# A change to a kernel

A Trainium2 kernel in raw Bass. Each change is traced through the code before it is run; then its result is given, and at the end why.

## The inputs

From the reference program:

~~~python
D_MODEL = 1024
BATCH = 1
SEQ = 256
DEPTH = 2
DEC_BATCH = 8
DEC_SEQ = 1
PAST_LEN = 2048
PAGE_SIZE = 128
D_A = D_MODEL // 2
H_A = 4
DK_A = D_A // H_A
DV_A = D_A // H_A
D_B = D_MODEL // 2
NB_B = 4
BS_B = D_B // NB_B
CONV_W = 4
RG_C = 8.0
H_C = 4
D_C = D_MODEL // 2
DK_C_TOT = D_MODEL // 4
DK_C = DK_C_TOT // H_C
DV_C = D_C // H_C
GATE_RANK = 16
GLA_TAU = 16.0
CHUNK = 64
FFN_DIM = 2816
N_SUB = 3
EPS = 1e-6
IN_SPLITS = (D_A, D_A, D_A, D_A, D_B, D_B, DK_C_TOT, DK_C_TOT, D_C, D_C, GATE_RANK, D_MODEL, D_MODEL, D_MODEL)
N_IN = sum(IN_SPLITS)
kernel_name = 'hybrid_hgrn2_rglru_gla_macaron_adaln_step'
_drawn_inputs = setup_inputs
def setup_inputs(seed: int = 0) -> dict:
    key = jax.random.key(seed)
    ks = iter(jax.random.split(key, 40))
    nrm = lambda shape, s: s * jax.random.normal(next(ks), shape, jnp.float32)
    a0 = jax.random.uniform(next(ks), (DEPTH, D_B), jnp.float32, minval=0.9, maxval=0.999)
    return {
        'x_prompt': nrm((BATCH, SEQ, D_MODEL), 1.0),
        'x_sample': nrm((DEC_BATCH, DEC_SEQ, D_MODEL), 1.0),
        'c_prompt': nrm((BATCH, D_MODEL), 1.0),
        'c_sample': nrm((DEC_BATCH, D_MODEL), 1.0),
        'state_hgrn': nrm((DEPTH, DEC_BATCH, H_A, DK_A, DV_A), 1.0),
        'state_conv': nrm((DEPTH, DEC_BATCH, CONV_W - 1, D_B), 1.0),
        'state_rglru': nrm((DEPTH, DEC_BATCH, D_B), 0.5),
        'state_gla': nrm((DEPTH, DEC_BATCH, H_C, DK_C, DV_C), 1.0),
        'w_ada': nrm((DEPTH, D_MODEL, N_SUB * 3 * D_MODEL), D_MODEL ** -0.5),
        'b_ada': nrm((DEPTH, N_SUB * 3 * D_MODEL), 0.02),
        'norm_gain': 1.0 + nrm((DEPTH, N_SUB, D_MODEL), 0.02),
        'w_ffn_in': nrm((DEPTH, 2, D_MODEL, 2 * FFN_DIM), D_MODEL ** -0.5),
        'w_ffn_out': nrm((DEPTH, 2, FFN_DIM, D_MODEL), FFN_DIM ** -0.5),
        'w_in': nrm((DEPTH, D_MODEL, N_IN), D_MODEL ** -0.5),
        'hgrn_lb_logits': nrm((DEPTH, D_A), 0.1),
        'hgrn_norm': 1.0 + nrm((DEPTH, DV_A), 0.02),
        'conv_w': nrm((DEPTH, CONV_W, D_B), CONV_W ** -0.5),
        'conv_b': nrm((DEPTH, D_B), 0.02),
        'rg_wa': nrm((DEPTH, NB_B, BS_B, BS_B), BS_B ** -0.5),
        'rg_ba': nrm((DEPTH, D_B), 0.02),
        'rg_wx': nrm((DEPTH, NB_B, BS_B, BS_B), BS_B ** -0.5),
        'rg_bx': nrm((DEPTH, D_B), 0.02),
        'rg_lambda': jnp.log(a0) - jnp.log1p(-a0),
        'gla_w_alpha': nrm((DEPTH, GATE_RANK, DK_C_TOT), GATE_RANK ** -0.5),
        'gla_b_alpha': nrm((DEPTH, DK_C_TOT), 0.02),
        'gla_norm': 1.0 + nrm((DEPTH, DV_C), 0.02),
        'w_br_a': nrm((DEPTH, D_A, D_MODEL), D_A ** -0.5),
        'w_br_b': nrm((DEPTH, D_B, D_MODEL), D_B ** -0.5),
        'w_br_c': nrm((DEPTH, D_C, D_MODEL), D_C ** -0.5),
        'w_out': nrm((DEPTH, D_MODEL, D_MODEL), D_MODEL ** -0.5),
        'final_norm': 1.0 + nrm((D_MODEL,), 0.02),
    }
def setup_inputs(seed=0):
    import zlib
    import numpy as np
    out = dict(_drawn_inputs(seed))
    spreads = {}
    factors = {'hgrn_norm': 4.955,
     'conv_b': 2.745,
     'rg_ba': 8.0,
     'rg_bx': 7.784,
     'gla_b_alpha': 4.283,
     'gla_norm': 5.151,
     'final_norm': 2.765}
    for name, (base, spread) in spreads.items():
        noise = np.random.default_rng([zlib.crc32(name.encode()), seed]).standard_normal(out[name].shape)
        drawn = base * np.exp(spread * noise) if base else spread * noise
        out[name] = __import__('jax').numpy.asarray(drawn.astype(out[name].dtype))
    for name, factor in factors.items():
        out[name] = (out[name] * factor).astype(out[name].dtype)
    return out
~~~

## The kernel

This version passes the check below. Parts that the changes do not touch are left out, as marked.

~~~python
import concourse.bass as bass
from concourse import mybir
from contextlib import ExitStack
F = mybir.dt.float32
FR = mybir.dt.float32r
I32 = mybir.dt.int32
ACT = mybir.ActivationFunctionType
ALU = mybir.AluOpType
P = 128
D = 1024
KT = D // P
T, NB = 256, 8
NT = T + NB
# ... lines 14 to 21 left out
UW = NT + 10
HY, HM = 8, 8
# ... lines 24 to 36 left out
def plan_ada():
    for l in range(NL):
        for stage, places, blocks in (
# ... lines 40 to 45 left out
            for n, place in enumerate(places[:2 * len(blocks)]):
# ... lines 47 to 61 left out
LOAD_AT = {load: c for c, load in enumerate(LOADS)}
# ... lines 63 to 131 left out
assert len(MIX) == U_MIX
COLS = dict(f=C_AF, q=C_AQ, i=C_AI, cq=C_CQ, ck=C_CK, cv=C_CV, bx=C_BX, bg=C_BG, cg=C_CG, ag=C_AG,
            ma=C_MA, mb=C_MB, mc=C_MC)
BY_ACT = {"bg", "wa", "wx", "ma", "mb", "mc", "i", "cq", "ck", "cv"}
def mixer_groups():
    out = []
    for u, (kind, what, j) in enumerate(MIX):
        e = "A" if what in BY_ACT else "V"
        if kind in ("in", "out"):
            out.append((e, what, j, u))
        elif kind == "rg":
            out += [(e, what, n, u) for n in range(4)]
        elif kind == "br":
            out += [(e, "br" + what, 2 * j + n, u) for n in range(2)]
        out += [("V", "so", i, u) for i in (4, 5) if AT["so"][i] == u]
        out += [("V", "kv", i, u) for i in range(6) if AT["kv"][i] == u]
    return out
MG = mixer_groups()
GI = {(what, j): n for n, (_, what, j, _) in enumerate(MG)}
def early(l, f):
    return HY if (l, f) != (0, 0) else 0
EV, G_BASE = "", {}
for _l in range(NL):
    for _stage in ("in0", "out0", "mix", "in1", "out1"):
        G_BASE[(_l, _stage)] = len(EV)
        if _stage == "mix":
            EV += "".join(g[0] for g in MG)
        elif _stage in ("out0", "out1"):
            EV += "V" * KT
        else:
            _e = early(_l, int(_stage[2]))
            EV += "V" * _e + "AV" * (FT - _e // 2)
def ev_count(e, g):
# ... lines 165 to 170 stand in the diff
          fnorm=68, bada=76, low=148, oml=152, nsp=156, nsp2=160)
NPAR = 164
LEVELS = [0, 1, 2, 4, 8, 16, 32, 64, 128]
PE_LV = {'A': (17, 20, 24, 28, 31, 33, 38, 43, 45), 'C': (24, 30, 34, 37, 41, 43, 48, 50, 54)}
RG_AT = {'tanh': 22,
         'gate': 27,
         'exp': 26,
         'square': 28,
         'scaled': 30,
         'root': 29,
         'u': 32,
         'scan': 32,
         'y': 35,
         'high': 37,
         'low': 37}
BATCHES = [("A", 0), ("A", 1), ("A", 2), ("A", 3), ("C", 0), ("C", 1)]
def trunk(nc, x_prompt, x_sample, c_prompt, c_sample, state_hgrn, state_conv, state_rglru, state_gla,
          w_ada, b_ada, norm_gain, w_ffn_in, w_ffn_out, w_in, hgrn_lb_logits, hgrn_norm, conv_w,
          conv_b, rg_wa, rg_ba, rg_wx, rg_bx, rg_lambda, gla_w_alpha, gla_b_alpha, gla_norm, w_br_a,
          w_br_b, w_br_c, w_out, final_norm, y_p, y_s, hg_p, hg_s, cv_p, cv_s, rl_p, rl_s, gl_p, gl_s):
    ctx = ExitStack()
    with ctx:
        def sem(name):
            return ctx.enter_context(nc.semaphore(name))
        def sb(name, shape, dt=F, c=ctx):
            return c.enter_context(nc.sbuf_tensor(name, shape, dt))
        raw = sb("raw", [P, RAW, UC])
        whi = sb("whi", [P, SLOTS, UC], FR)
        wlo = sb("wlo", [P, SLOTS, UC], FR)
        x = sb("x", [P, KT, NT])
        hH = sb("hH", [P, KT, NT], FR)
        hL = sb("hL", [P, KT, NT], FR)
        tmp = sb("tmp", [P, KT, NT])
        mod = sb("mod", [P, 72, 9])
        Gs = sb("Gs", [P, KT, 9])
# ... lines 206 to 215 left out
        us = sb("us", [P, KT, NB])
# ... lines 217 to 252 left out
        with ExitStack() as cu:
            uH = sb("uH", [P, KT, UW], FR, c=cu)
            uL = sb("uL", [P, KT, UW], FR, c=cu)
        with ExitStack() as cf:
            uf = sb("uf", [P, KT, NT], c=cf)
        zH = sb("zH", [P, 4, NT], FR, c=c2)
        zL = sb("zL", [P, 4, NT], FR, c=c2)
        qA, kA = sb("qA", [P, 4, NT], c=c2), sb("kA", [P, 4, NT], c=c2)
        ca = sb("ca", [P, NT], c=c2)
        B, Q, K = {"A": bA, "C": bC}, {"A": qA, "C": qC}, {"A": kA, "C": kC}
        YH = {"a": yH[:, 0:4], "b": yH[:, 4:8], "c": zH[:, 0:4]}
        YL = {"a": yL[:, 0:4], "b": yL[:, 4:8], "c": zL[:, 0:4]}
        flat = lambda t_: t_[:, :, :].rearrange("p k t -> p (k t)")
        O = {"A": Q["A"], "C": V["C"]}
        VT = {"A": VTA, "C": flat(V["A"])[:, 0:D].rearrange("p (t n) -> p t n", t=2)}
        KTT = {"A": flat(K["A"])[:, 0:D].rearrange("p (t n) -> p t n", t=2),
               "C": flat(K["C"])[:, 0:512].rearrange("p (t n) -> p t n", t=2)}
        both_c = X["C"][:, :, :, :].rearrange("p a k t -> p (a k t)")
        stF = {"A": both_c[:, 0:512].rearrange("p (h v) -> p h v", h=H),
               "C": both_c[:, 512:1024].rearrange("p (h v) -> p h v", h=H)}
        vblk = [X["A"][:, 0].rearrange("p k t -> p (k t)")[:, n * 512:(n + 1) * 512] for n in range(2)]
        DEC = {"A": X["A"][:, 1, :, 0:T], "C": X["C"][:, 1, :, 0:T]}
        crow, hrow = X["A"][0:24, 0, 0:2].rearrange("p k t -> p (k t)"), X["A"][0:NB, 1, 0:2].rearrange("p k t -> p (k t)")
        gate_c = [sg[:, 0], sg[:, 1], X["A"][:, 1, 2], X["A"][:, 1, 3], XB[:, 0], XB[:, 1], XB[:, 2], XB[:, 3]]
        BK = [ctx.enter_context(nc.psum_tensor(f"bank{i}", [P, 512], F)) for i in range(8)]
        AUX = BK[4:]
        landed = [sem(f"landed{i}") for i in range(RAW)]
        first_in = [sem(f"first_in{i}") for i in range(FIRST // 4)]
        hi_done = sem("hi_done")
        lo_done = sem("lo_done")
        unit_done = sem("unit_done")
        evac = {"A": sem("evac_act"), "V": sem("evac_dve")}
        PER = {}
        S = {}
        def event(name, per=1):
            S[name], PER[name] = sem(name), per
        for name, per in (
# ... lines 290 to 296 stand in the diff
                ("ca_mm", 1), ("ca_done", 1), ("C_alpha", 1), ("C_z", 1), ("A_abs", 1), ("A_ln", 1), ("A_ls", 1), ("A_f", 1), ("A_ek", 1), ("A_k", 1),
                ("C_abs", 1), ("C_ln", 1), ("C_ls", 1), ("C_f", 1),
                ("A_up", 9), ("A_mm", 9), ("A_sc", 9), ("C_up", 9), ("C_mm", 9), ("C_sc", 9),
                ("A_vT", 1), ("A_vTe", 1), ("C_vT", 2), ("C_vTe", 2), ("A_qs", 1), ("C_qs", 1),
                ("A_sT", 1), ("A_sTe", 1), ("C_sT", 1), ("C_sTe", 1), ("rg_u", 1),
                ("conv", 1), ("conv_hi", 1), ("conv_lo", 1), ("rg_mm", 6), ("rg_arg", 1), ("rg_tanh", 1), ("rg_nt", 1),
                ("rg_sqrt", 1), ("yb", 1), ("yb_hi", 1), ("yb_lo", 1), ("tailT", 1), ("tail_evac", 1), ("xb_free", 1),
                ("A_o", 1), ("A_oe", 1), ("C_o", 1), ("C_oe", 1),
                ("A_kT", 1), ("A_kTe", 1), ("C_kT", 1), ("C_kTe", 1),
                ("A_S", 1), ("A_Se", 1), ("C_S", 1), ("C_Se", 1),
                ("vblk", 4), ("kv", 6), ("st_f", 6), ("st_new", 6), ("so", 6), ("so_T", 6), ("soe", 6),
                ("A_sq", 1), ("A_w", 1), ("A_ms", 1), ("A_root", 1), ("A_rec", 1), ("A_spread", 2), ("A_y", 2), ("A_hi", 1),
                ("A_lo", 1), ("C_sq", 1), ("C_w", 1), ("C_ms", 1), ("C_root", 1), ("C_rec", 1), ("C_spread", 2), ("C_y", 2),
                ("C_hi", 1), ("C_lo", 1),
                ("br_sum", 16), ("g_tanh", 12), ("m_hi", 8), ("m_low", 6), ("m_lo", 2)):
            event(name, per)
        st_in = [sem(f"st_in{i}") for i in range(2)]
        st_out = [sem(f"st_out{i}") for i in range(2)]
        fin_out = sem("fin_out")
        stored = sem("stored")
        direct = sem("direct")
        rows_in = sem("rows_in")
        set_mask = sem("set_mask")
        alpha_in = sem("alpha_in")
        dve_seq = sem("dve_seq")
        act_seq = sem("act_seq")
        set_load = [sem(f"set_load{i}") for i in range(3)]
        set_pool, set_pe, set_dve, set_act = (sem(n) for n in ("set_pool", "set_pe", "set_dve", "set_act"))
        fin_dve, fin_act, fin_pe, y_out = (sem(n) for n in ("fin_dve", "fin_act", "fin_pe", "y_out"))
        def wait(eng, name, L, i=0):
            eng.wait_ge(S[name], L * PER[name] + i + 1)
        def bc(ap, shape):
            return ap.broadcast_to(shape)
# ... lines 330 to 353 left out
        def split_hi(act, n):
# ... lines 355 to 359 left out
            nc.scalar.activation(whi[:, s, 0:w], raw[:, r, 0:w], ACT.Copy).then_inc(hi_done, 1)
        def split_lo(dve, n):
# ... lines 362 to 365 left out
            nc.vector.tensor_tensor(wlo[:, s, 0:w], raw[:, r, 0:w], whi[:, s, 0:w].bitcast(F),
                                    ALU.subtract).then_inc(lo_done, 1)
# ... lines 368 to 413 left out
        N_ROWS = sum(len(r) for r in row_src) + NL
        block = ctx.enter_context(nc.Block())
        @block.sync
        def _(sp):
            r3 = lambda ap, k: ap.rearrange("p (k n) -> p k n", k=k)
            def ada_load(n):
                l, k = ADA_BLOCKS[n // 8]
                kt = n % 8
                src = w_ada[l, kt * P:(kt + 1) * P, k * D:(k + 1) * D]
# ... lines 423 to 474 left out
            for n, (t, half) in enumerate(((0, 1), (1, 1))):
# ... lines 476 to 481 left out
        def _(pe):
# ... lines 483 to 499 left out
            def ada_units(n0, count):
                for n in range(n0, n0 + count):
                    b, kt = n // 8, n % 8
                    ps = ada_bank(b)
                    if kt == 0 and ADA_BEFORE[b] is not None:
# ... lines 505 to 512 left out
                    for j in range(4):
                        last = mm(ps[32 * j:32 * j + 32, 0:256].rearrange("p (b i) -> p b i", i=32),
                                  cst[:, kt], src[:, j], start=(kt == 0), stop=(kt == KT - 1))
# ... lines 516 to 525 left out
                if k == KT - 1:
                    last.then_inc(S["ms_done"], 1)
            def add_final_squares(k):
                wait(pe, "sq_ready", NL, k)
                last = mm(AUX[3][:, 0:NT], ones[:, 0:P], tmp[:, k], start=(k == 0), stop=(k == KT - 1))
                if k == KT - 1:
                    last.then_inc(S["ms_done"], 1)
            def spread_root(L, sub):
                wait(pe, "rec_q", L, sub)
                for j in range(4):
                    last = mm(AUX[3][:, 128 + NT // 4 * j:128 + NT // 4 * (j + 1)], bc(ident[:, 32 * j:32 * j + 1], [P, P]),
                              rq[:, :], start=True, stop=True)
                last.then_inc(S["spread_q"], 1)
            def keep_warm(n):
                for _ in range(n):
                    mm(AUX[2][:, 0:T], ones[:, 0:P], ones[:, :], start=True, stop=True)
            def ffn(L, f):
                si, so = f"in{f}", f"out{f}"
                first = early(L, f)
                if f == 1:
                    wait(pe, "tail_evac", L)
                    wait(pe, "ada_turned", 0, ADA_BLOCKS.index((L, 7)))
                for k in range(U_IN):
                    n = unit(L, si, k)
                    unit_ready(pe, n)
                    b = (k + 3 * f) % 4
                    if k >= 4:
                        group_done(pe, L, si, k - 4)
                    elif f == 1 and b < 3:
                        group_done(pe, L, "mix", last_on_bank(b))
                    elif f == 0 and L:
                        group_done(pe, L - 1, "out1", 4 + (b + 1) % 4)
                    for kt in range(KT):
# ... lines 559 to 565 stand in the diff
                                    add_squares(L, 2, KT - 2)
                                add_squares(L, 2 * f, KT - 1)
                            if k == 1 and kt == 4:
                                spread_root(L, 2 * f)
                            continue
                        if (L, f, k) == (0, 0, 0):
                            pe.wait_ge(set_dve, 3 + KT + 1 + kt + 1)
                        elif k == first and kt % 2 == 0:
                            wait(pe, "h_lo", L, f * 8 + kt // 2)
                        last = mm3(BK[b][:, 0:NT], n % SLOTS, kt * P, hH[:, kt], hL[:, kt], kt == 0, kt == KT - 1)
                    last.then_inc(unit_done, 1)
                    ada_group(L, si, k)
                for k in range(U_OUT):
                    n = unit(L, so, k)
                    t, part = k // 3, k % 3
                    unit_ready(pe, n)
                    if k < 3:
                        wait(pe, "hid_lo", L, f * FT + (7, 15, FT - 1)[k])
                    if part == 0:
                        group_done(pe, L, *((so, t - 4) if t >= 4 else (si, U_IN - 4 + t)))
                    for i in range(OUT_K[part]):
                        kt = part * 8 + i
                        last = mm3(in_bank(f, t)[:, 0:NT], n % SLOTS, i * P, hidH[:, kt], hidL[:, kt],
                                   kt == 0, kt == FT - 1)
                    last.then_inc(unit_done, 1)
                    if part == 1 and t in (4, 7) and (L, f) == (NL - 1, 1):
                        for i in range(t - 4 if t == 4 else 4, min(t, KT - 1)):
                            final_T(i)
                        for i in range(t - 4 if t == 4 else 4, min(t, KT - 1)):
                            add_final_squares(i)
                    elif part == 1 and t == 7:
                        for i in range(KT - 1):
                            add_squares(L, 2 * f + 1, i)
# ... lines 599 to 607 left out
            def ca_sums(L):
                pe.wait_ge(alpha_in, (L + 1) * 80)
                for j in range(4):
                    for kt in (2 * j, 2 * j + 1):
                        last = mm(AUX[3][32 * j:32 * j + 32, 0:NT], wca[:, kt, :], tmp[:, kt], start=(kt % 2 == 0),
                                  stop=(kt % 2 == 1))
# ... lines 614 to 624 left out
            def level(L, br, li):
# ... lines 626 to 638 left out
                for tile in range(2):
                    if m == 128 and tile == 1:
                        continue
                    for h in range(H):
                        rows_ = slice(0, P) if br == "A" else slice(64 * (h % 2), 64 * (h % 2) + 64)
# ... lines 644 to 662 left out
            def sample_T(L, br):
# ... lines 664 to 666 left out
                for p_ in range(2):
                    for g in range(4):
                        rows_ = slice(0, P) if br == "A" else slice(64 * (g // 2), 64 * (g // 2) + 64)
# ... lines 670 to 707 left out
            def sample_kv(L, i, bank):
# ... lines 709 to 718 left out
                for g in range(2 * (j % 2), 2 * (j % 2) + 2) if br == "A" else range(4):
                    r_ = slice(32 * g, 32 * g + 32)
                    o_ = slice(0, P) if br == "A" else slice(64 * (g // 2), 64 * (g // 2) + 64)
# ... lines 722 to 727 left out
            def sample_o(L, i, bank):
# ... lines 729 to 734 left out
                for e in range(1 if br == "A" else 2):
                    rows_ = slice(0, P) if br == "A" else slice(64 * e, 64 * e + 64)
# ... lines 737 to 741 left out
            def head_ms(L, br):
                wait(pe, br + "_sq", L)
                base = 0 if br == "A" else 2
                for h in range(H):
                    last = mm(AUX[base][32 * h:32 * h + 32, 0:NT], ones[:, 0:32], X["A"][:, 0, h], start=True, stop=True)
                last.then_inc(S[br + "_ms"], 1)
            def head_spread(L, br, pair):
                base = 0 if br == "A" else 2
                if pair == 0:
                    wait(pe, br + "_rec", L)
                    wait(pe, "soe", L, 5)
                else:
                    wait(pe, br + "_y", L, 0)
                for e in range(2):
                    r_ = 32 * (2 * pair + e)
                    last = mm(AUX[base + e][:, 0:NT], bc(ident[r_:r_ + 32, r_:r_ + 1], [32, P]),
                              X["A"][r_:r_ + 32, 1, 0], start=True, stop=True)
                last.then_inc(S[br + "_spread"], 1)
            def mixer(L):
                g = [0]
                def take_bank():
                    if g[0] < 3:
                        group_done(pe, L, "out0", 4 + g[0])
                    if g[0] >= 3:
                        group_done(pe, L, "mix", g[0] - 3)
                    g[0] += 1
                    return BK[(g[0] - 1) % 3]
                for u, (kind, what, j) in enumerate(MIX):
                    n = unit(L, "mix", u)
                    s = n % SLOTS
                    unit_ready(pe, n)
                    if kind == "in":
                        ps = take_bank()
# ... lines 775 to 781 stand in the diff
                                if u == 1 and k == 4:
                                    spread_root(L, 1)
                                continue
                            if u == HM and k % 2 == 0:
                                wait(pe, "h_lo", L, 4 + k // 2)
                            last = mm3(ps[:, 0:NT], s, k * P, hH[:, k], hL[:, k], k == 0, k == KT - 1)
                    elif kind == "rg":
                        wait(pe, "conv_lo", L)
                        for n in range(4):
                            last = mm3(take_bank()[:, 0:NT], s, n * P, zH[:, n], zL[:, n], True, True)
                            if n < 3:
                                last.then_inc(S["rg_mm"], 1)
                    elif kind == "br":
                        wait(pe, {"a": "A_lo", "b": "yb_lo", "c": "C_lo"}[what], L)
                        for n in range(2):
                            ps = take_bank()[:, 0:NT]
                            for k in range(4):
                                last = mm3(ps, s, k * 256 + n * P, YH[what][:, k], YL[what][:, k], k == 0, k == 3)
                    elif j == 0:
                        unit_ready(pe, n + 1)
                        two = [take_bank()[:, 0:NT] for _ in range(2)]
                        for i, ks_ in ((0, range(6)), (1, range(6)), (0, (6, 7))):
                            for k in ks_:
                                if k < 6:
                                    wait(pe, "m_low", L, k)
                                else:
                                    wait(pe, "m_lo", L, k - 6)
                                last = mm3(two[i], (n + i) % SLOTS, k * P, yH[:, k], yL[:, k], k == 0, k == KT - 1)
                    else:
                        ps = two[1] if j == 1 else take_bank()[:, 0:NT]
                        for k in range(6 if j == 1 else 0, KT):
                            last = mm3(ps, s, k * P, yH[:, k], yL[:, k], k == 0, k == KT - 1)
                    last.then_inc(unit_done, 1)
# ... lines 815 to 908 left out
        def _(pool):
# ... lines 910 to 935 left out
            for k in range(1, 7):
                pm_(g.tensor_tensor(mask[:, k, :], mask[:, k, :], mask[:, k + 1, :], ALU.subtract))
# ... lines 938 to 968 left out
            def mixer(L):
                lx = slice(L, L + 1)
# ... lines 971 to 979 left out
                wait(pool, "x_ready", L, 2 * KT - 1)
# ... lines 981 to 1004 left out
                for n in range(6):
                    wait(pool, "m_hi", L, n)
                    g.tensor_tensor(yL[:, n], tmp[:, n], yH[:, n].bitcast(F), ALU.subtract).then_inc(S["m_low"], 1)
# ... lines 1008 to 1020 left out
        def _(act):
            def a(out, in_, func, **k):
                return nc.scalar.activation(out, in_, func, **k)
# ... lines 1024 to 1032 left out
            for k in range(KT):
                if k == 0:
                    wait(act, "x_ready", 0, KT - 1)
# ... lines 1036 to 1046 left out
                act.wait_ge(act_seq, seq[0])
            def square(L, i):
                wait(act, "x_ready", L, i)
                a(tmp[:, i % KT], x[:, i % KT], ACT.Square).then_inc(S["sq_ready"], 1)
            def load_sqrt(L):
                a(scrap[:, :], epst[:, :], ACT.Sqrt)
            def root(L, sub):
                wait(act, "ms_done", L, sub)
                a(rq[:, :], AUX[3][:, 0:NT // 4], ACT.Sqrt, bias=epst[:, 0:1], scale=1.0 / D).then_inc(S["root_q"], 1)
            def root_copy(L, sub):
                wait(act, "spread_q", L, sub)
                a(rstd[:, 0, 0:NT], AUX[3][:, 128:128 + NT], ACT.Copy).then_inc(S["root_done"], 1)
            def norm_pair(L, sub, p_):
                if p_ == 0:
                    wait(act, "G_ready", L, sub)
                wait(act, "xn_ready", L, sub * 4 + p_)
                for k in range(2 * p_, 2 * p_ + 2):
                    last = a(tmp[:, k, 0:T], tmp[:, k, 0:T], ACT.Identity, scale=Gs[:, k, 0:1],
                             bias=mod[:, sub * 24 + k, 0:1])
                last.then_inc(S["h_p"], 1)
            def high(L, sub, p_):
                wait(act, "h_p", L, sub * 4 + p_)
                if p_ == 0:
                    wait(act, "h_s", L, sub)
                a(hH[:, 2 * p_:2 * p_ + 2], tmp[:, 2 * p_:2 * p_ + 2], ACT.Copy).then_inc(S["h_hi"], 1)
            def apply_norm(L, sub):
                for p_ in range(4):
                    norm_pair(L, sub, p_)
                    if p_ >= 1:
                        high(L, sub, p_ - 1)
                high(L, sub, 3)
            def shift_high(l, sub):
                wait(act, "mod_ready", 0, ADA_BLOCKS.index((l, 3 * sub)))
# ... lines 1080 to 1088 stand in the diff
                if f == 1:
                    act.wait_ge(stored, (L + 1) * 64)
                    act.wait_ge(fin_out, (L + 1) * 32)
                if not first:
                    a(scrap[:, :], epst[:, :], ACT.Silu)
                for k in range(U_IN):
                    n, pair = unit(L, si, k), k // 2
                    if k < first:
                        split_hi(act, n + LOOK)
                        if k == 0:
                            root(L, sub)
                            continue
                        if k == 1:
                            root_copy(L, sub)
                            nc.scalar.preload_act_table_set("silu_and_others")
                        if k % 2 == 1:
                            te = early_tile(k - 1)
                            wait(act, "te_s", e, pair)
                            a(te[:, 0:T], te[:, 0:T], ACT.Silu, bias=te[:, NT:NT + 1])
                            a(te[:, T:NT], te[:, T:NT], ACT.Silu).then_inc(S["sil_done"], 1)
                        if 1 <= k < 5:
                            norm_pair(L, sub, k - 1)
                        if 2 <= k < 6:
                            high(L, sub, k - 2)
                        if k % 2 == 0 or k == first - 1:
                            p_ = (k - 1) // 2
                            wait(act, "hid_f", e, p_)
                            a(hidH[:, p_], hid[:, p_ % 2, 0:NT], ACT.Copy).then_inc(S["hid_hi"], 1)
                    elif k % 2 == 0:
                        unit_used(act, n)
                        a(sil[:, pair % 2, 0:NT], in_bank(f, k)[:, 0:NT], ACT.Silu).then_inc(evac["A"], 1)
                        split_hi(act, n + LOOK)
                    else:
                        split_hi(act, n + LOOK)
                        group_done(act, L, si, k)
                        a(hidH[:, pair], hid[:, pair % 2, 0:NT], ACT.Copy).then_inc(S["hid_hi"], 1)
# ... lines 1125 to 1144 left out
            def final_scaled(k):
                c = PC["fnorm"] + k
                a(uf[:, k], x[:, k], ACT.Copy, scale=par_all[:, 0, c:c + 1]).then_inc(fin_act, 1)
            def mixer(L):
                z, x0, x1, kk = B["A"], X["A"][:, 0], X["A"][:, 1], K["A"]
                EVAC = {
                    "i": (ACT.Copy, lambda j: V["A"][:, j]),
                    "cq": (ACT.Copy, lambda j: Q["C"][:, j]), "ck": (ACT.Copy, lambda j: K["C"][:, j]),
                    "cv": (ACT.Copy, lambda j: V["C"][:, j]),
# ... lines 1154 to 1158 left out
                for u, (kind, what, j) in enumerate(MIX):
# ... lines 1160 to 1175 left out
                    for n, (e, w, t, ug) in enumerate(MG):
# ... lines 1177 to 1193 left out
                        kw = dict(scale=0.5) if fn == ACT.Tanh else dict(scale=64.0 ** -0.5) if w == "cq" else {}
# ... lines 1195 to 1198 left out
                    if what in ("q", "cg", "ag"):
# ... lines 1200 to 1203 left out
                        a(dst[:, j], BK[GI[(what, j)] % 3][:, 0:NT], ACT.Tanh, scale=0.5)\
                            .then_inc(S["g_tanh"], 1)
                    if u == AT["ca"] + 1:
                        wait(act, "ca_mm", L)
                        a(ca[:, :], AUX[3][:, 0:NT], ACT.Copy).then_inc(S["ca_done"], 1)
                        for t in range(4):
                            wait(act, "fb", L, 4 + t)
                            wait(act, "fb_s", L, 4 + t)
                            a(tmp[:, t], XB[:, t], ACT.Identity, scale=par_all[:, L, PC["convw"] + 12 + t:PC["convw"] + 13 + t],
                              bias=par_all[:, L, PC["convb"] + t:PC["convb"] + t + 1]).then_inc(S["conv_base"], 1)
                    for br, w_ in (("A", 512), ("C", 256)):
                        if u == AT[br + "_kT"] + 1:
                            wait(act, br + "_kT", L)
                            for t in range(2):
                                last = a(KTT[br][:, t], AUX[(0 if br == "A" else 2) + t][:, 0:w_], ACT.Copy)
                            last.then_inc(S[br + "_kTe"], 1)
                    for i in range(6):
                        br, j_ = BATCHES[i]
                        if u == AT["st"][i]:
                            act.wait_ge(st_in[i % 2], L * 64 + st_in_count(i))
                            wait(act, br + "_f", L)
                            for b in range(NB):
                                last = a(st[:, i % 2, b], st[:, i % 2, b], ACT.Copy, scale=B[br][:, j_, T + b:T + b + 1])
# ... lines 1227 to 1236 left out
                    if u == EARLY_AT["A_f"]:
                        own(L)
                        for h in range(H):
                            oml, low_ = (par_all[:, L, PC[n_] + h:PC[n_] + h + 1] for n_ in ("oml", "low"))
                            last = a(z[:, h], x0[:, h], ACT.Identity, scale=oml, bias=low_)
# ... lines 1242 to 1249 left out
                    if u == EARLY_AT["C_f"]:
                        wait(act, "C_ls", L)
                        a(B["C"][:, :, :], X["C"][:, 0], ACT.Exp, scale=1.0 / 16.0).then_inc(S["C_f"], 1)
# ... lines 1253 to 1255 left out
                    if u == EARLY_AT["conv_hi"]:
                        wait(act, "conv", L)
                        a(zH[:, :], tmp[:, 0:4], ACT.Copy).then_inc(S["conv_hi"], 1)
                    if u == AT["A_vT"] + 1:
                        wait(act, "A_vT", L)
                        for t in range(2):
                            last = a(VT["A"][:, t], AUX[t][:, :], ACT.Copy)
                        last.then_inc(S["A_vTe"], 1)
                    if u == AT["A_sT"] + 1:
                        wait(act, "A_sT", L)
                        a(kvT["A"][:, :, :].rearrange("p j n -> p (j n)"), AUX[2][:, :], ACT.Copy).then_inc(S["A_sTe"], 1)
                    if u == AT["C_sT"] + 1:
                        wait(act, "C_sT", L)
                        a(kvT["C"][:, :, :].rearrange("p j n -> p (j n)"), AUX[1][:, 0:384], ACT.Copy).then_inc(S["C_sTe"], 1)
                    for t in range(2):
                        if u == AT["C_vT"][t] + 1:
                            wait(act, "C_vT", L, t)
                            a(VT["C"][:, t], AUX[1][:, :], ACT.Copy).then_inc(S["C_vTe"], 1)
                    if u == RG_AT["tanh"]:
                        evacuated(act, L, "wa", 3)
                        for jj in range(4):
                            c, c2_ = PC["nsp"] + jj, PC["nsp2"] + jj
                            A_(a(GT["A"][:, jj], tmp[:, 4 + jj], ACT.Tanh, scale=par_all[:, L, c:c + 1], bias=par_all[:, L, c:c + 1]))
                    if u == RG_AT["exp"]:
                        own(L)
                        for jj in range(4):
                            c, c2_ = PC["nsp"] + jj, PC["nsp2"] + jj
                            last = a(tmp[:, 4 + jj], tmp[:, 4 + jj], ACT.Exp, scale=par_all[:, L, c2_:c2_ + 1],
# ... lines 1284 to 1288 left out
                    if u == RG_AT["high"]:
                        wait(act, "yb", L)
                        a(yH[:, 4:8], XB[:, 4:8], ACT.Copy).then_inc(S["yb_hi"], 1)
                    O_SCALE = {"A": 0.5, "C": 1.0}
                    for br in "AC":
                        base = 0 if br == "A" else 2
                        if u == AT[br + "_out"] + 1:
                            wait(act, br + "_o", L)
                            for t in range(2):
                                last = a(O[br][:, 2 * t:2 * t + 2, 0:T],
                                         AUX[base + t][:, :].rearrange("p (h t) -> p h t", h=2), ACT.Copy,
                                         scale=O_SCALE[br])
                            last.then_inc(S[br + "_oe"], 1)
                        if u == AT[br + "_S"] + 1:
                            wait(act, br + "_S", L)
                            dk = P if br == "A" else 64
                            a(stF[br][0:dk], AUX[base][0:dk, :].rearrange("p (h v) -> p h v", h=4), ACT.Copy)\
                                .then_inc(S[br + "_Se"], 1)
                    for br in "AC":
# ... lines 1308 to 1317 left out
                        if u == at["root"]:
# ... lines 1319 to 1323 left out
                            a(X["A"][:, 1, 0], AUX[0 if br == "A" else 2][:, 0:NT], ACT.Sqrt, bias=epst[:, 0:1],
                              scale=1.0 / P).then_inc(S[br + "_root"], 1)
                        if u == at["high"]:
                            wait(act, br + "_y", L, 1)
                            a(YH[br.lower()], O[br][:, :, :], ACT.Copy).then_inc(S[br + "_hi"], 1)
                    if u > 0 and MIX[u - 1][:2] == ("br", "c"):
                        for n in range(2 * MIX[u - 1][2], 2 * MIX[u - 1][2] + 2):
                            wait(act, "br_sum", L, 8 + n)
                            a(yH[:, n], tmp[:, n], ACT.Copy).then_inc(S["m_hi"], 1)
# ... lines 1333 to 1345 left out
            for k in range(KT):
# ... lines 1347 to 1349 left out
                if k == 0:
                    act.wait_ge(set_dve, dve_tiles + KT + 1)
                    a(hH[:, :, T:NT], tmp[:, :, T:NT], ACT.Copy).then_inc(set_act, 1)
# ... lines 1353 to 1362 left out
            a(rstd[:, 0, 0:NT], AUX[3][:, 0:NT], ACT.Sqrt, bias=epst[:, 0:1], scale=1.0 / D).then_inc(fin_act, 1)
            act.wait_ge(fin_dve, 1)
            for t, bank in enumerate((AUX[0], AUX[2])):
                a(stage[:, t, 0:512], bank[:, :], ACT.Copy, scale=rc[:, t:t + 1]).then_inc(fin_act, 1)
# ... lines 1367 to 1370 left out
        def _(dve):
# ... lines 1372 to 1397 left out
            dve.sem_inc(S["x_ready"], KT)
# ... lines 1399 to 1401 left out
            for c in (slice(PC["rba"], PC["rbx"] + 4), slice(PC["hnorm"], PC["gnorm"] + 1)):
# ... lines 1403 to 1409 left out
            st_(tt(s8(0), logits, bc(setup_t[:, 2:3, 0:4], [P, NL, 4]), ALU.subtract))
# ... lines 1411 to 1417 left out
            st_(tt(s4(1), s4(3), s4(0), ALU.subtract))
            st_(tt(s4(0), s4(0), s4(0), ALU.subtract))
# ... lines 1420 to 1454 left out
                if k % 3 == 2:
                    gates(l, k // 3)
            def gains(L, sub):
                gain = par_all[:, L, PC["gain"] + sub * 8:PC["gain"] + sub * 8 + 8].rearrange("p (k o) -> p k o", o=1)
                v.scalar_tensor_tensor(Gs[:, :, :], mod[:, sub * 24 + 8:sub * 24 + 16, :], 1.0,
                                       bc(gain, [P, KT, 9]), ALU.add, ALU.mult).then_inc(S["G_ready"], 1)
            def gates(L, sub):
                V_(v.tensor_single_scalar(gate[:, :, :], mod[:, sub * 24 + 16:sub * 24 + 24, :], 0.5, ALU.mult))
            def scale_samples(L, sub):
                own(L)
                wait(dve, "G_ready", L, sub)
                V_(tt(tmp[:, :, T:NT], tmp[:, :, T:NT], Gs[:, :, 1:9], ALU.mult))
                own(L)
                tt(tmp[:, :, T:NT], tmp[:, :, T:NT], mod[:, sub * 24:sub * 24 + 8, 1:9], ALU.add)\
                    .then_inc(S["h_s"], 1)
            def inverse_root(L, sub):
                wait(dve, "root_q", L, sub)
                v.reciprocal(rq[:, :], rq[:, :]).then_inc(S["rec_q"], 1)
            def normed_samples(L, sub):
                wait(dve, "root_done", L, sub)
                V_(tt(tmp[:, :, T:NT], x[:, :, T:NT], bc(rstd[:, :, T:NT], [P, KT, NB]), ALU.mult))
            def normed(L, sub, p_):
                k = slice(2 * p_, 2 * p_ + 2)
                tt(tmp[:, k, 0:T], x[:, k, 0:T], bc(rstd[:, :, 0:T], [P, 2, T]), ALU.mult)\
                    .then_inc(S["xn_ready"], 1)
            def low(L, sub, p_):
                k = slice(2 * p_, 2 * p_ + 2)
                wait(dve, "h_hi", L, sub * 4 + p_)
                tt(hL[:, k], tmp[:, k], hH[:, k].bitcast(F), ALU.subtract).then_inc(S["h_lo"], 1)
            def shift_low(L, b):
                sub = (b + 1) % 3
                wait(dve, "shift_hi", L, b)
# ... lines 1487 to 1502 stand in the diff
                group_done(dve, *group)
                return te
            def add_tile(L, ps, t):
                V_(tt(t8[:, t], ps[:, T:NT], gate[:, t, 1:9], ALU.mult))
                v.scalar_tensor_tensor(x[:, t, 0:T], ps[:, 0:T], gate[:, t, 0:1], x[:, t, 0:T], ALU.mult, ALU.add)\
                    .then_inc(evac["V"], 1)
                own(L)
                V_(tt(x[:, t, T:NT], x[:, t, T:NT], t8[:, t], ALU.add))
                own(L)
                dve.sem_inc(S["x_ready"], 1)
            def ffn(L, f):
                si, so = f"in{f}", f"out{f}"
                first, sub, e = early(L, f), 2 * f, early_of(L, f)
                if f == 1:
                    dve.wait_ge(stored, (L + 1) * 64)
                    dve.wait_ge(fin_out, (L + 1) * 32)
                def low_hidden(pair):
                    wait(dve, "hid_hi", L, pair + f * FT)
                    tt(hidL[:, pair], hid[:, pair % 2, 0:NT], hidH[:, pair].bitcast(F), ALU.subtract)\
                        .then_inc(S["hid_lo"], 1)
                for k in range(U_IN):
                    n, pair = unit(L, si, k), k // 2
                    split_lo(dve, n + LOOK)
                    ps = in_bank(f, k)
                    if k < first:
                        if k == 0:
                            inverse_root(L, sub)
                            wait(dve, "root_done", L, sub)
                        unit_used(dve, n)
                        te = take_early(ps, k, (L, si, k))
                        add_s = tt(te[:, T:NT], te[:, T:NT], te[:, NT + 1:UW - 1], ALU.add)
                        if k % 2 == 0:
                            add_s.then_inc(S["te_s"], 1)
                        else:
                            V_(add_s)
                            s_ = early_tile(k - 1)
                            wait(dve, "sil_done", e, pair)
                            v.scalar_tensor_tensor(te[:, 0:T], te[:, 0:T], te[:, NT:NT + 1], s_[:, 0:T], ALU.add, ALU.mult)
                            own(L)
                            tt(te[:, T:NT], te[:, T:NT], s_[:, T:NT], ALU.mult).then_inc(S["hid_f"], 1)
# ... lines 1543 to 1561 left out
                for k in range(U_OUT):
# ... lines 1563 to 1572 left out
                    if k in U_AT:
                        if k == 13:
                            wait(dve, "G_ready", *((L, 1) if f == 0 else (L + 1, 0)))
# ... lines 1576 to 1579 left out
            def mixer(L):
# ... lines 1581 to 1663 left out
                for u, (kind, what, j) in enumerate(MIX):
# ... lines 1665 to 1712 left out
                    if u > 0 and MIX[u - 1][:2] == ("br", "c"):
                        for n in range(2 * MIX[u - 1][2], 2 * MIX[u - 1][2] + 2):
# ... lines 1715 to 1717 left out
                            tt(yL[:, n], tmp[:, n], yH[:, n].bitcast(F), ALU.subtract).then_inc(S["m_lo"], 1)
                    if (what, j) == ("o", 0):
                        split_lo(dve, n_unit + LOOK)
                    for n, (e, w, t, ug) in enumerate(MG):
# ... lines 1722 to 1725 left out
                        if w == "o":
                            own(L)
                            add_tile(L, ps, t)
                            if t == 0:
                                wait(dve, "G_ready", L, 2)
# ... lines 1731 to 1778 left out
                    if u == EARLY_AT["A_ls"]:
                        wait(dve, "A_ln", L)
                        own(L)
                        V_(tt(x0, x0, x1, ALU.subtract))
                        own(L)
                        tt(kk[:, :, :], x0, z[:, :, :], ALU.subtract).then_inc(S["A_ls"], 1)
                    if u == EARLY_AT["C_ls"]:
                        wait(dve, "C_ln", L)
                        own(L)
                        tt(c0_, c0_, c1_, ALU.subtract).then_inc(S["C_ls"], 1)
# ... lines 1789 to 1796 left out
                    if u == EARLY_AT["conv_lo"]:
                        wait(dve, "conv_hi", L)
                        tt(zL[:, :], cv, zH[:, :].bitcast(F), ALU.subtract).then_inc(S["conv_lo"], 1)
# ... lines 1800 to 1843 left out
                    if u == RG_AT["low"]:
                        wait(dve, "yb_hi", L)
                        tt(yL[:, 4:8], bg, yH[:, 4:8].bitcast(F), ALU.subtract).then_inc(S["yb_lo"], 1)
                        own(L)
                    for br in "AC":
# ... lines 1849 to 1868 left out
                        if u == at["low"]:
                            wait(dve, br + "_hi", L)
                            tt(YL[br.lower()], O[br][:, :, :], YH[br.lower()].bitcast(F), ALU.subtract)\
# ... lines 1872 to 1882 left out
            wait(dve, "G_ready", 0, 0)
            for k in range(KT):
                v.scalar_tensor_tensor(tmp[:, k, 0:T], x[:, k, 0:T], Gs[:, k, 0:1], rstd[:, 0, 0:T], ALU.mult, ALU.mult)\
                    .then_inc(set_dve, 1)
            own(0)
            V_(tt(tmp[:, :, T:NT], tmp[:, :, T:NT], Gs[:, :, 1:9], ALU.mult))
# ... lines 1889 to 1894 left out
            for k in range(KT):
                dve.wait_ge(set_act, 4 + k + (k > 0))
                last = v.scalar_tensor_tensor(hL[:, k, 0:T], tmp[:, k, 0:T], mod[:, k, 0:1], hH[:, k, 0:T].bitcast(F),
                                             ALU.add, ALU.subtract)
                if k == 0:
                    dve.wait_ge(set_act, 5)
                    last = tt(hL[:, :, T:NT], tmp[:, :, T:NT], hH[:, :, T:NT].bitcast(F), ALU.subtract)
# ... lines 1902 to 1916 left out
            for t, bank in enumerate((AUX[1], BK[3])):
# ... lines 1918 to 1928 left out
def kernel(**inputs):
# ... lines 1930 to 1938 left out
    for i, shape in enumerate(_OUTS):
        args.append(nc.dram_tensor(f"out_{i}", shape, F, kind="ExternalOutput").ap())
# ... lines 1941 to 1943 left out
~~~

## The check

Each version is built for the chip and then run in the instruction-level simulator with its race detector on. The run must end, and the outputs must be finite and agree with the reference within bounds. A version can fail by a data race, a semaphore race, a deadlock, NaN or inf, wrong values, a read of memory that it has not written, or a refusal by the build. The simulator fills memory that was never written with NaN and refuses most reads of bytes that still belong to an earlier tile. The race detector takes semaphore waits and drains, with what follows from them, as order. Queue order serves between TensorE's matmuls and transposes, except in the row-tile case below; on another engine it does not order a compute instruction's write after an earlier compute instruction's read, whatever the distance. It also counts as data races, when nothing orders them, two engines on one PSUM bank and 32-partition quadrant, reads included; two matmuls from different row tiles of one tiling mode into one bank and quadrant; and two Pool instructions in which different Q7 cores both read or both write the same 16 partitions, the cores being counted from each operand's start partition. A wait on an engine's compute instruction covers its earlier compute instructions. Most reads of SBUF or PSUM bytes last written under another tensor's name are refused, padding included.

## Change 1, to the kernel above

~~~diff
--- before.py
+++ after.py
@@ -165,6 +165,13 @@
     return EV[:g].count(e)
 def last_on_bank(b):
     return max(n for n in range(len(MG)) if n % 3 == b)
+U_GROUPS = (range(0, 4), range(4, 7), range(7, 8))
+U_END = {g[-1]: i for i, g in enumerate(U_GROUPS)}
+U_LAST = {t: g[-1] for g in U_GROUPS for t in g}
+def u_tile_at(b, t):
+    return b * (KT + 3) + t + sum(e < t for e in U_END)
+def u_group_at(b, i):
+    return u_tile_at(b, U_GROUPS[i][-1]) + 1
 U_AT = {13: 0, 14: 1, 15: 2, 16: 3, 17: 4, 18: 5, 20: 6}
 SCRATCH = 4096
 PC = dict(gain=0, convw=24, convb=40, rba=44, rbx=48, lam=52, glab=56, hnorm=58, gnorm=59, lb=60,
@@ -290,7 +297,7 @@
                 ("ada_used", 8), ("ada_turned", 1), ("mod_ready", 1), ("sq_ready", 3 * KT), ("ms_done", 3), ("root_done", 3),
                 ("xn_ready", 12), ("G_ready", 3), ("h_p", 12), ("h_s", 3), ("h_hi", 12), ("h_lo", 12),
                 ("hid_hi", 2 * FT), ("hid_lo", 2 * FT), ("x_ready", 3 * KT),
-                ("u_s", 3 * KT), ("u_hi", 3 * KT), ("u_lo", 3 * KT), ("shift_hi", 3), ("te_s", HY // 2), ("sil_done", HY // 2), ("hid_f", HY // 2),
+                ("u_s", 3 * 3), ("u_hi", 3 * (KT + 3)), ("u_lo", 3 * KT), ("shift_hi", 3), ("te_s", HY // 2), ("sil_done", HY // 2), ("hid_f", HY // 2),
                 ("fb", 8), ("fb_s", 8), ("conv_base", 4),
                 ("root_q", 3), ("rec_q", 3), ("spread_q", 3),
                 ("state_rows", 1), ("rowsT", 1), ("rows_evac", 1),
@@ -559,7 +566,7 @@
                         if k < first:
                             if k == 0:
                                 ul, ub = u_of(L, 2 * f)
-                                wait(pe, "u_lo", ul, ub * KT + kt)
+                                wait(pe, "u_lo", ul, ub * KT + U_LAST[kt])
                             last = mm3(BK[b][:, 0:UW], n % SLOTS, kt * P, uH[:, kt], uL[:, kt], kt == 0, kt == KT - 1)
                             if k == 0 and kt == 5:
                                 if f == 1:
@@ -775,7 +782,7 @@
                         for k in range(KT):
                             if u < HM:
                                 if u == 0:
-                                    wait(pe, "u_lo", L, k)
+                                    wait(pe, "u_lo", L, U_LAST[k])
                                 last = mm3(ps[:, 0:UW], s, k * P, uH[:, k], uL[:, k], k == 0, k == KT - 1)
                                 if u == 0 and k == 5:
                                     add_squares(L, 1, KT - 1)
@@ -1080,9 +1087,16 @@
                 a(uH[:, :, UW - 1:UW], mod[:, sub * 24:sub * 24 + 8, 0:1], ACT.Copy)
                 a(uH[:, :, NT:UW - 1], mod[:, sub * 24:sub * 24 + 8, :], ACT.Copy).then_inc(S["shift_hi"], 1)
             def u_high(L, b, t):
-                wait(act, "u_s", L, b * KT + t)
-                a(uH[:, t, 0:T], x[:, t, 0:T], ACT.Copy, scale=Gs[:, t, 0:1])
-                a(uH[:, t, T:NT], us[:, t], ACT.Copy).then_inc(S["u_hi"], 1)
+                if t == 0:
+                    l, sub = (L, b + 1) if b < 2 else (L + 1, 0)
+                    wait(act, "G_ready", l, sub)
+                wait(act, "x_ready", L, (b + 1) * KT + t)
+                a(uH[:, t, 0:T], x[:, t, 0:T], ACT.Copy, scale=Gs[:, t, 0:1]).then_inc(S["u_hi"], 1)
+                if t in U_END:
+                    i = U_END[t]
+                    g = slice(U_GROUPS[i][0], t + 1)
+                    wait(act, "u_s", L, b * 3 + i)
+                    a(uH[:, g, T:NT], us[:, g], ACT.Copy).then_inc(S["u_hi"], 1)
             def ffn(L, f):
                 si, so = f"in{f}", f"out{f}"
                 first, sub, e = early(L, f), 2 * f, early_of(L, f)
@@ -1487,16 +1501,24 @@
                 for c, n in ((UW - 1, 1), (NT, 9)):
                     tt(uL[:, :, c:c + n], mod[:, sub * 24:sub * 24 + 8, 0:n], uH[:, :, c:c + n].bitcast(F), ALU.subtract)
             def u_samples(L, t):
+                if t not in U_END:
+                    return
+                g = slice(U_GROUPS[U_END[t]][0], t + 1)
                 own(L)
-                tt(us[:, t], x[:, t, T:NT], Gs[:, t, 1:9], ALU.mult).then_inc(S["u_s"], 1)
+                tt(us[:, g], x[:, g, T:NT], Gs[:, g, 1:9], ALU.mult).then_inc(S["u_s"], 1)
             def u_low(L, b, t):
                 if t == 0:
                     shift_low(L, b)
-                wait(dve, "u_s", L, b * KT + t)
-                wait(dve, "u_hi", L, b * KT + t)
+                wait(dve, "u_hi", L, u_tile_at(b, t))
                 v.scalar_tensor_tensor(uL[:, t, 0:T], x[:, t, 0:T], Gs[:, t, 0:1], uH[:, t, 0:T].bitcast(F),
                                        ALU.mult, ALU.subtract)
-                tt(uL[:, t, T:NT], us[:, t], uH[:, t, T:NT].bitcast(F), ALU.subtract).then_inc(S["u_lo"], 1)
+                if t in U_END:
+                    i = U_END[t]
+                    g = slice(U_GROUPS[i][0], t + 1)
+                    wait(dve, "u_s", L, b * 3 + i)
+                    wait(dve, "u_hi", L, u_group_at(b, i))
+                    tt(uL[:, g, T:NT], us[:, g], uH[:, g, T:NT].bitcast(F), ALU.subtract)\
+                        .then_inc(S["u_lo"], len(U_GROUPS[i]))
             def take_early(ps, k, group):
                 te = early_tile(k)
                 tt(te, ps[:, 0:UW], rstd[:, 0, :], ALU.mult).then_inc(evac["V"], 1)
~~~

### Trace

1. The diff, hunk by hunk.
   - Hunk 1 adds the tile groups 0-3, 4-6 and 7, the maps `U_END` and `U_LAST`, and the index functions `u_tile_at` and `u_group_at`.
   - Hunk 2 changes the per-layer counts: `u_s` from 24 to 9, `u_hi` from 24 to 33. `u_lo` stays at 24.
   - Hunks 3 and 4 change the TensorE waits on `u_lo` in `ffn` and `mixer` to the last tile of the group.
   - Hunk 5 changes `u_high`: it now waits on `G_ready` and `x_ready`, writes columns 0:T of `uH` per tile, and writes T:NT once per group after `u_s`.
   - Hunk 6 changes `u_samples` to one write of `us` per group, and `u_low` to new `u_hi` indices, a grouped sample subtraction and an increment of 4, 3 or 1.

2. The maps. `U_END` = {3:0, 6:1, 7:2}. `U_LAST` gives 3 for tiles 0-3, 6 for 4-6 and 7 for 7. ScalarE increments `u_hi` within one b in this order: tiles 0,1,2,3 (indices 0-3), group 0 (4), tiles 4,5,6 (5,6,7), group 1 (8), tile 7 (9), group 2 (10). `u_tile_at(0,4)` = 4+1 = 5, `u_tile_at(0,6)` = 7, `u_tile_at(0,7)` = 7+2 = 9. `u_group_at` gives 3+1 = 4, 7+1 = 8 and 9+1 = 10. All agree. For b=1 the base is 11 and for b=2 it is 22, with last index 32, so the per-layer total of 33 matches `3 * (KT + 3)`. Layer 1 starts at 33, and its first wait is for 34.

3. `u_s` and `u_lo`. `u_s` rises three times per b, and the waits use `b * 3 + i`, nine per layer. `u_lo` rises by 4, 3, 1, which is 8 per b. TensorE at kt=0 waits for value 4 (b=0, L=0), met by the first increment. At kt=4 it waits for 7, and at kt=7 for 8. For b=2 the values are 20, 23, 24. Exact in every case.

4. Does any wait on `u_lo` rest on a value reached too early? Each increment sits on the grouped `tt(uL[:, g, T:NT]...)`, which follows the `scalar_tensor_tensor` of each tile in the group on VectorE. A wait on it covers those earlier ones, `shift_low` included. That subtraction itself follows the wait on `u_group_at`, so ScalarE's `uH` writes for all columns are ordered ahead of TensorE's reads. No hole is left.

5. Is an increment of 4 on a compute instruction allowed? The Trainium skill's overview (Key Constraints) says compute semaphores increment by 1, set against 16 for DMA. Printed engine instructions use 1, while `dve.sem_inc(S["x_ready"], KT)` adds 8 through a separate sequencer operation. No printed line shows a builder check against an engine-attached 4, and no line shows it accepted. This stays a risk, not a finding.

6. Does `x_ready` index the right tile? The start gives `dve.sem_inc(S["x_ready"], KT)` = 8. Each `add_tile` adds 1: out0, mixer out and out1, 24 per layer. Tile t of stage b in layer L brings the count to 24L + 8 + 8b + t + 1. `wait(act, "x_ready", L, (b + 1) * KT + t)` asks for 24L + 8(b+1) + t + 1, the same number. For L=0, b=2, t=7 that is 32, also right.

7. Is x complete at that count? In `add_tile` the prompt columns are written by the `scalar_tensor_tensor` that increments `evac["V"]`. Then comes `V_(tt(x[:, t, T:NT]...))`, then `own(L)`, then `sem_inc`. The helpers' bodies are left out. Their use shows `V_` counting an instruction and `own` waiting for the count, and the later instruction covers the earlier. ScalarE reads finished data.

8. `Gs`. The old wait on `u_s` carried the order from `gains` to ScalarE; that order now needs its own line. For t=0, b=0 maps to (L,1), b=1 to (L,2), b=2 to (L+1,0). These match VectorE's `wait(dve, "G_ready", *((L, 1) if f == 0 else (L + 1, 0)))` and the mixer's `wait(dve, "G_ready", L, 2)`. Later tiles follow on the same queue behind that wait.
   In the other direction, a later `gains` overwrites `Gs` after ScalarE's read. VectorE still waits for each tile's `u_hi` in `u_low` first, so the read has finished.

9. VectorE reads in `u_low` after the middle tiles' `own(L)` is gone. For t=1, `u_samples` returns at once. `u_low` reads `x[:, 1, 0:T]`, written earlier by the same engine, where the Trainium skill's VectorE page warns that the drain does not make a read-after-write safe. The wait on `u_hi` index 1 follows ScalarE's wait on `x_ready`, which itself follows the `own`. The order therefore stands already from that `own`, and arrives through ScalarE as well.

10. `us` across stages. At t=3 the product covers x tiles 0-3, columns T:NT, shape [P,4,8], with `Gs[:, g, 1:9]` of the same shape. All four tiles have been added by then: in `ffn`, U_AT reaches tile 3 at unit 16 while tile 3 finishes at unit 11, and `own(L)` precedes the product. ScalarE reads `us[:, g]` after `u_s`. VectorE's wait on `u_group_at` falls after that read, so the next stage's write cannot catch it. VectorE's own read of `us` has the `u_s` wait ahead of it, and the next stage's `own` calls follow it before the rewrite.

11. Could `uH` be overwritten too early now that ScalarE no longer waits on `u_s` per tile? The last early TensorE readers of `uH` belong to the previous in-stage or mixer start. An `x_ready` from an out-stage comes after VectorE's evacuation of a later TensorE group, so those matmuls are done. `uH` also shares space with `zH`, `zL` and `qA`. In mixer out, each o group consumes all of m, which follows the branch matmuls, and TensorE's `m_low` wait covers Pool's earlier work. VectorE's earlier reads of `O["A"]` precede the `own` in `add_tile`. The aliases are retired by the same chain. Lines around 1731 are left out and are not judged.

12. Can the engines wait in a ring? At t=3 ScalarE raises tile index 3 and then waits on `u_s` 0. VectorE raises `u_s` in `u_samples`, before `u_low` asks for `u_hi`. The former `u_low` waited on `u_s` of its own tile, so it stood after `u_samples`. TensorE waiting on tile 3 at kt=0 needs only the out groups it has already issued, and tile 7 likewise. The call sites in `ffn` are left out, but each group-end wait pairs with the same t as the earlier per-tile wait did.

13. Operands. `uH[:, g, T:NT]` and `us[:, g]` are both [P,n,8] in SBUF. The FR operand is read through `.bitcast(F)` as elsewhere. No new allocation is made. `U_GROUPS` uses no name defined later, and `KT` exists at that point.

14. Weighing. All counters agree, and the order that `u_s` used to carry is replaced by `G_ready`, `x_ready` and the two `u_hi` waits. The riskiest new access is ScalarE's read of `x[:, t, 0:T]` and `Gs` ahead of `u_s`, closed by `wait(act, "x_ready", L, (b + 1) * KT + t)` and `wait(act, "G_ready", l, sub)`. What remains open is a builder refusal of the increment of 4 and any unseen wait on the renumbered `u_hi`. The version is expected to pass.

Verdict before the run: it passes the check (chance of passing: 86 in 100).

### Result

The version passed the check.

## Why change 1 passed

A near version failed with a data race:

~~~text
RaceCondition: Single-core race (core 0)
WRITE(x) without proper synchronization with prior op READ(x) which is Activation instruction #187, but this WRITE is only synchronized with Activation instructions through #186.
Prior Instruction I-14948 : ACT Activation wait:S[x_ready]>=8 out=[dt.float32r@uH_set+1918:[[2192, 128], [1, 256]]] in=[dt.float32@x_set+1848:[[2112, 128], [1, 256]], 0, dt.float32@Gs_set+63:[[72, 128], [1, 1]], 0] func=ActivationFunctionType.Copy  update:S[u_hi]++1
[cut]
~~~

From that version to this one:

~~~diff
--- before.py
+++ after.py
@@ -1091,5 +1091,5 @@
                     l, sub = (L, b + 1) if b < 2 else (L + 1, 0)
                     wait(act, "G_ready", l, sub)
-                wait(act, "x_ready", L, b * KT + t)
+                wait(act, "x_ready", L, (b + 1) * KT + t)
                 a(uH[:, t, 0:T], x[:, t, 0:T], ACT.Copy, scale=Gs[:, t, 0:1]).then_inc(S["u_hi"], 1)
                 if t in U_END:
~~~

`u_high` used to wait on each tile's `u_s`, raised by VectorE after that tile's `add_tile` and `own(L)`. Now ScalarE reads `x[:, t, 0:T]` before the group's `u_s`, and at L=0, b=0, t=7 only `wait(act, "x_ready", L, (b + 1) * KT + t)` orders this read after VectorE's write. `x_ready` starts at 8, and `add_tile` adds 1 per tile after its `own(L)`. At L=0, b=0, t=7 the wait therefore asks for 16, reached once the tile is updated.

The near version used `b * KT + t`, which asks for 8 there, a value already present from `dve.sem_inc(S["x_ready"], KT)`. The message shows exactly this: `wait:S[x_ready]>=8`, `x_set+1848` = 7 × 264 and `Gs_set+63` = 7 × 9, both tile 7. The writer is cut; likely it is `add_tile`'s write of `x[:, t, 0:T]`. The deciding rule, from the check and the message, is that an x write and a read on another engine need a semaphore order.

The moved `Gs` read has `wait(act, "G_ready", l, sub)`. The renumbered `u_hi` (11 per stage, 33 per layer) and the `u_lo` steps of 4, 3 and 1 (8 per stage) agree with their waits. Whether the near version gives wrong values on a chip is not run.

The trace in hindsight. The forecast was right. Step 6 decided it: 24L + 8 + 8b + t + 1 on both sides, the index the near version had wrong; steps 7 and 8 close the finished write and `Gs`. The pass settles step 5's doubt for the build and simulator only: an increment of 4 on a VectorE instruction is accepted, while its behaviour on a chip is not run. It also settles step 12's ring and step 14's unseen waits for the simulator. Steps 7, 11 and 12 rested partly on left-out lines: the helper bodies, the allocation scopes behind the `uH` aliasing, and the call sites.

To carry over. When a read is moved ahead of the semaphore that carried its order, recompute the value its replacement wait asks for, initial increments included, and check that the value is not already reached before the write.
